# A change to a kernel

A Trainium2 kernel in raw Bass. Each change is traced through the code before it is run; then its result is given, and at the end why.

## The inputs

From the reference program:

~~~python
D_MODEL = 1024
BATCH = 1
SEQ = 512
DEPTH = 2
MEM_LEN = 256
ROPE_THETA = 10000.0
EPS = 1e-6
Q_BLOCK = 128
MAX_POS_OFFSET = 4096
DIFF_HEADS = 8
DIFF_HEAD_DIM = 64
DIFF_V_DIM = 2 * DIFF_HEAD_DIM
DIFF_QK_W = DIFF_HEADS * 2 * DIFF_HEAD_DIM
DIFF_V_W = DIFF_HEADS * DIFF_V_DIM
MLA_HEADS = 8
MLA_Q_LORA = 384
MLA_KV_LORA = 256
MLA_NOPE_DIM = 64
MLA_ROPE_DIM = 32
MLA_V_DIM = 64
MLA_QK_DIM = MLA_NOPE_DIM + MLA_ROPE_DIM
MLA_V_W = MLA_HEADS * MLA_V_DIM
CROSS_HEADS = 4
CROSS_HEAD_DIM = 128
CROSS_W = CROSS_HEADS * CROSS_HEAD_DIM
N_BRANCHES = 3
D_FF = 4 * D_MODEL
IN_SIZES = (DIFF_QK_W, DIFF_QK_W, DIFF_V_W, MLA_Q_LORA, MLA_KV_LORA + MLA_ROPE_DIM, CROSS_W, N_BRANCHES * D_MODEL)
IN_WIDTH = sum(IN_SIZES)
D_MIX = D_MODEL
W_GROUP = D_MIX // 4
HEAD_DIM = 64
ROT_DIM = HEAD_DIM // 4
ROPE_THETA_2 = 500000.0
DSA_HEADS = W_GROUP // HEAD_DIM
IDX_HEADS = 8
IDX_DIM = 32
IDX_ROT = IDX_DIM // 4
DSA_TOPK = 256
NSA_HEADS = W_GROUP // HEAD_DIM
CMP_LEN = 32
def setup_inputs(seed=0):
    out = dict(first_inputs(seed))
    for name, value in second_inputs(seed + 1).items():
        if name != "x":
            out[name + "_2"] = value
    return out
def setup_inputs(seed=0):
    import zlib
    import numpy as np
    out = dict(_drawn_inputs(seed))
    spreads = {}
    factors = {'g_mix': 4.753,
     'b_gate': 8.0,
     'diff_q_gain': 8.0,
     'diff_k_gain': 7.863,
     'diff_lambda': 3.702,
     'diff_out_gain': 7.744,
     'mla_qa_gain': 8.0,
     'mla_kva_gain': 8.0,
     'mla_q_gain': 8.0,
     'mla_k_gain': 8.0,
     'mem_gain': 8.0,
     'cross_q_gain': 8.0,
     'cross_k_gain': 8.0,
     'g_mlp': 2.876,
     'pe_cmp_2': 64.0,
     'norm_w_2': 4.89,
     'w_cmp_k_2': 8.0,
     'w_cmp_v_2': 3.893,
     'pool_scale_2': 8.0}
    for name, (base, spread) in spreads.items():
        noise = np.random.default_rng([zlib.crc32(name.encode()), seed]).standard_normal(out[name].shape)
        drawn = base * np.exp(spread * noise) if base else spread * noise
        out[name] = __import__('jax').numpy.asarray(drawn.astype(out[name].dtype))
    for name, factor in factors.items():
        out[name] = (out[name] * factor).astype(out[name].dtype)
    return out
~~~

## The kernel

This version passes the check below. Parts that the changes do not touch are left out, as marked.

~~~python
from contextlib import ExitStack
import math
import numpy as np
import concourse.bass as bass
from concourse import mybir
F32 = mybir.dt.float32
BF16 = mybir.dt.bfloat16
F32R = mybir.dt.float32r
I32 = mybir.dt.int32
ALU = mybir.AluOpType
ACT = mybir.ActivationFunctionType
AX = mybir.AxisListType
P = 128
SEQ, D, DEPTH, MEM = 512, 1024, 2, 256
TT = SEQ // P
KC = D // P
W512 = 512
EPS = 1e-6
NEG = -1e30
MARK = -3e38
DH, DHD = 8, 64
MH, MQK, MNOPE, MROPE, MV = 8, 96, 64, 32, 64
QLORA, KVLORA = 384, 256
CH, CHD = 4, 128
FF = 4 * D
C_DQ, C_DV, C_LAT, C_XQ, C_GATE = 0, 2048, 3072, 3744, 4256
LATW = QLORA + KVLORA + MROPE
HD2, IH, ID, TOPK = 64, 8, 32, 128
NCMP, CLEN, CSTR = 31, 32, 16
ROT, IROT = 16, 8
A_Q, A_K, A_V, A_QI, A_KI, A_WI = 0, 256, 320, 384, 640, 672
A_W = 680
Z_AGATE, Z_B, Z_BGATE, Z_C = 680, 936, 1588, 1844
B_Q, B_KC, B_VC, B_KS, B_VS, B_KW, B_VW, B_G = 0, 256, 320, 384, 448, 512, 576, 640
B_W = 652
SLOTS = 4
PARTS = 2
def per_slab(g):
    return 2 if g["cols"][1] == W512 // 2 and g["chunks"] % 2 == 0 else 1
def slabs_of(groups):
    return [(name, k) for name, g in groups.items() if g.get("w") is not None for k in range(0, g["chunks"], per_slab(g))]
class Order:
    def __init__(self, groups):
        self.groups = groups
        self.names = list(groups)
        hosts = [n for n in self.names if "inside" not in groups[n]]
        self.half = {n: k % 2 for k, n in enumerate(hosts)}
        self.half |= {n: 1 - self.half[groups[n]["inside"]] for n in self.names if n not in self.half}
    def index(self, name):
        return self.names.index(name)
    def emptied(self, name):
        upto = self.names[:self.index(name) + 1]
        return (sum(self.groups[n]["by"] == "act" for n in upto),
                sum(self.groups[n]["by"] == "dve" for n in upto))
def program(nc, io, out):
    ctx = ExitStack()
    with ctx:
        def sb(name, shape, dt=F32):
            return ctx.enter_context(nc.sbuf_tensor(name, shape, dt))
        def sem(name):
            return ctx.enter_context(nc.semaphore(name))
# ... lines 62 to 69 left out
            "parts": sb("weight_parts", [P, PARTS, 2, W512], F32R),
# ... lines 71 to 86 left out
        for name, where, at, chunks, width in (("memt", "arena_at", 0, KC, MEM), ("ot", "arena_at", 0, 16, SEQ),
                                               ("ut", "arena_at", 0, 16, SEQ), ("latt", "outs_at", 0, 5, SEQ),
                                               ("mrg", "outs_at", 0, KC, SEQ)):
# ... lines 90 to 92 left out
        m["ps"] = ctx.enter_context(nc.psum_tensor("ps", [P, 8, W512], F32))
# ... lines 94 to 109 left out
def prologue(nc, io, m, loaded, x_landed, angles, sines):
# ... lines 111 to 121 left out
    MAGIC = 1.5 * 2 ** 23
    PI = float(np.nextafter(np.float32(math.pi), np.float32(0)))
    with nc.Block() as block:
        @block.sync
        def _(sp):
            sp.dma_start(m["ident"][:], io["c_ident"]).then_inc(loaded, 16)
            sp.dma_start(masks, io["c_masks"]).then_inc(loaded, 16)
            sp.dma_start(freq, io["c_freq"].partition_broadcast(P)).then_inc(loaded, 16)
            with nc.allow_non_contiguous_dma("positions, four bytes each"):
                sp.dma_start(pos_i, io["positions"].rearrange("a (t p) -> p (a t)", p=P)).then_inc(loaded, 16)
            for t in range(2, TT):
                sp.dma_start(m["x"][:, t, :], io["x"][0, t * P:(t + 1) * P, :]).then_inc(x_landed, 16)
        @block.vector
        def _(dve):
# ... lines 136 to 147 left out
            for k, shift in ((0, 0.25), (1, 0.0)):
# ... lines 149 to 154 left out
                v.drain()
                for i, c in enumerate((C1, C2, C3)):
                    v.scalar_tensor_tensor(r, turns, -c, ang if i == 0 else r, ALU.mult, ALU.add)
                    v.drain()
# ... lines 159 to 165 left out
        def _(act):
            for t in range(2):
                act.dma_start(m["x"][:, t, :], io["x"][0, t * P:(t + 1) * P, :]).then_inc(x_landed, 16)
            act.wait_ge(x_landed, 16 * TT)
            for t in range(TT):
                nc.scalar.activation(view(m["arena"], t * D, D), m["x"][:, t, :], ACT.Square, accum_out=m["x_squares"][:, 0, t:t + 1])
            act.wait_ge(angles, 1)
            nc.scalar.activation(rope[:], red, ACT.Sin)
            nc.scalar.drain().then_inc(sines, 1)
LAYER_SEMS = (
    "slab_high", "slab_split",
    "parts_free",
    "high_written",
    "banks_full",
    "act_emptied", "dve_emptied",
    "squares", "squares_used",
    "mean_squares", "roots",
    "small_loaded", "mem_loaded", "lam_dots", "lam_exps",
    "mem_normed", "h_normed", "cross_normed", "latent_normed", "diff_roped", "mla_roped",
    "outs_ready", "gated", "merging_done", "merged_high", "merged",
    "scores", "maxed", "exped", "scaled", "turned", "turned_copied", "weighted", "finished",
    "index_scores", "index_relu", "index_added",
    "a_ready", "b_ready", "blocks_ready", "cmp_done", "cmp_ready", "chosen", "feature_done", "pooled",
    "w_small", "left_turned", "left_split", "h_normed_act", "row_scaled", "row_squares", "x_added", "pool_mixed", "mla_scales",
)
class Layer:
    def __init__(self, nc, m, s, groups, layer):
        self.nc, self.m, self.s, self.groups, self.layer = nc, m, s, groups, layer
        self.order = Order(groups)
        self.slabs = slabs_of(groups)
        self.slab_at = {key: n for n, key in enumerate(self.slabs)}
        self.last = [None, None]
        self.highs = 0
        self.high_by_act = ()
        self.first_wait = {}
    def banks(self, name):
        k = self.order.half[name]
        return self.m["ps"][:, 4 * k:4 * k + 4, :]
    def load_slabs(self, sp):
        for n, (name, k) in enumerate(self.slabs):
            g = self.groups[name]
            if n >= SLOTS:
                sp.wait_ge(self.s["slab_split"], n - SLOTS + 1)
            c0, width = g["cols"]
            r0, per = g.get("row0", 0) + k * P, per_slab(g)
            src = g["w"][bass.ds(self.layer, 1), r0:r0 + per * P, c0:c0 + width]
            sp.dma_start(self.m["ring"][:, n % SLOTS, 0:per * width].rearrange("p (k n) -> p k n", k=per),
                         src.rearrange("a (k p) n -> p (a k) n", p=P)).then_inc(self.s["slab_landed"][n % SLOTS], 16)
    def parts_of(self, n):
        g = self.groups[self.slabs[n][0]]
        width = g["cols"][1] * per_slab(g)
        return (self.m["ring"][:, n % SLOTS, 0:width],) + tuple(self.m["parts"][:, n % PARTS, j, 0:width] for j in range(2))
    def wait_slab(self, eng, n):
        eng.wait_ge(self.s["slab_landed"][n % SLOTS], 16 * (n // SLOTS + 1))
        if n >= PARTS:
            old, k_old = self.slabs[n - PARTS]
            last_of = lambda x: self.groups[x]["chunks"] - per_slab(self.groups[x])
            if k_old == last_of(old):
                eng.wait_ge(self.s["banks_full"], self.order.index(old) + 1)
            else:
                eng.wait_ge(self.s["parts_free"], sum(c < last_of(x) for x, c in self.slabs[:n - PARTS + 1]))
    def split_slabs(self, pool, between=None):
        for n, (name, k) in enumerate(self.slabs):
            if between and k == 0 and name in between:
                between[name]()
            raw, high, low = self.parts_of(n)
            if n not in self.high_by_act:
                self.wait_slab(pool, n)
                self.nc.gpsimd.tensor_tensor(high, raw, self.m["zero"][:].broadcast_to([P, raw.shape[1]]),
                                             ALU.add).then_inc(self.s["slab_high"], 1)
            pool.wait_ge(self.s["slab_high"], n + 1)
            self.nc.gpsimd.tensor_tensor(low, raw, high.bitcast(F32), ALU.subtract).then_inc(self.s["slab_split"], 1)
    def write_slab_highs(self, act, numbers):
        for n in numbers:
            raw, high, _ = self.parts_of(n)
            self.wait_slab(act, n)
            act.wait_ge(self.s["slab_high"], n)
            self.nc.scalar.activation(high, raw, ACT.Copy).then_inc(self.s["slab_high"], 1)
    def emptied(self, eng, name):
        a, d = self.order.emptied(name)
        if a:
            eng.wait_ge(self.s["act_emptied"], a)
        if d:
            eng.wait_ge(self.s["dve_emptied"], d)
    def begin(self, pe, name):
        half = self.order.half[name]
        if self.last[half]:
            self.emptied(pe, self.last[half])
        self.last[half] = name
        if half in self.first_wait:
            pe.wait_ge(*self.first_wait.pop(half))
    def attend(self, pe, A, lo, hi, before_turns=None, projection=None, finished=None):
# ... lines 258 to 260 left out
            def scores():
                self.emptied(pe, first)
                A.scores(lo)
                A.scores(lo + 1)
            self.project(pe, *before_turns, {4: scores})
        else:
            self.emptied(pe, first)
        parts = [(0, A.scores), (3, A.turn), (4, A.weight)]
        for i in range(lo, hi + 1):
            A.round(i, lo, hi, parts, ahead)
            if i == lo:
                self.emptied(pe, max(self.last, key=self.order.index))
        self.first_wait = {0: (self.s["exped"], hi), 1: (self.s["finished"], finished or hi)}
        tail = [lambda i=i: A.round(i, lo, hi, parts) for i in (hi + 1, hi + 2, hi + 3)]
        if projection:
            self.project(pe, *projection, {1 + k: f for k, f in enumerate(tail)})
        else:
            for f in tail:
                f()
    def project(self, pe, name, act, before=None):
        self.begin(pe, name)
        g, banks, parts = self.groups[name], self.banks(name), self.m["parts"]
        width, chunks, at = g["cols"][1], g["chunks"], g.get("at", 0)
        per = per_slab(g)
        for k in range(0, chunks, per):
            n = self.slab_at[name, k]
            if before and k in before:
                before[k]()
            tiles = g.get("tiles", TT) if g["major"] == "token" else width // P
            for i, (a, b) in enumerate(((0, 0), (1, 0), (0, 1))):
                if i != 1:
                    pe.wait_ge(self.s["slab_split" if b else "slab_high"], n + 1)
                for j in range(per):
                    w, h = parts[:, n % PARTS, b, j * width:(j + 1) * width], act[a][:, at + k + j, :]
                    ends = dict(start=k + j == 0 and i == 0, stop=k + j == chunks - 1 and i == 2)
                    for t in range(tiles):
                        cut = slice(t * P, (t + 1) * P)
                        if g["major"] == "token":
                            last = self.nc.tensor.matmul(banks[:, t, 0:width], h[:, cut], w, **ends)
                        else:
                            last = self.nc.tensor.matmul(banks[:, t, :], w[:, cut], h, **ends)
            last.then_inc(self.s["banks_full" if k + per == chunks else "parts_free"], 1)
    def turn(self, pe, name, tiles, per_bank=W512):
        self.begin(pe, name)
        banks = self.banks(name)
        for bank, col, src in tiles:
            width = src.shape[1]
            dst = banks[0:width, bank, col:col + P]
            if width == P:
                last = self.nc.tensor.transpose(dst, src, self.m["ident"][:])
            else:
                last = self.nc.tensor.matmul(dst, src, self.m["ident"][:], start=True, stop=True)
        last.then_inc(self.s["banks_full"], 1)
    def turn_rows(self, pe, names, rows, normed):
        for name in names:
            self.begin(pe, name)
        for t, (signal, count) in enumerate(normed):
            pe.wait_ge(self.s[signal], count)
            for k, name in enumerate(names):
                for c in range(4):
                    src = rows[:, t, (4 * k + c) * P:(4 * k + c + 1) * P]
                    last = pe.transpose(self.banks(name)[:, c, t * P:(t + 1) * P], src, self.m["ident"][:])
                if t == TT - 1:
                    last.then_inc(self.s["banks_full"], 1)
    def add_scaled(self, dve, name, half, scale):
        v, x = self.nc.vector, self.m["x"]
        self.full(dve, name)
        for t in range(TT):
            cols = x[:, t, half * W512:(half + 1) * W512]
            last = v.scalar_tensor_tensor(cols, self.banks(name)[:, t, :], scale[:, t:t + 1], cols, ALU.mult, ALU.add)
        last.then_inc(self.s["dve_emptied"], 1)
    def add_left(self, dve, name, junk, scale=None):
        v, x, sq = self.nc.vector, self.m["x"], self.m["x_squares"]
        if scale is not None:
            self.add_scaled(dve, name, 0, scale)
        else:
            self.full(dve, name)
            v.tensor_tensor(x[:, :, 0:W512], self.banks(name), x[:, :, 0:W512], ALU.add).then_inc(self.s["dve_emptied"], 1)
        v.drain()
        for t in range(TT):
            cols = x[:, t, 0:W512]
            v.scalar_tensor_tensor(junk[:, t, 0:W512], cols, 1.0, cols, ALU.mult, ALU.mult, accum_out=sq[:, 0, t:t + 1])
    def add_right(self, dve, name, times, scale=None):
        v, x = self.nc.vector, self.m["x"]
        self.full(dve, name)
        for t in range(TT):
            cols = x[:, t, W512:]
            if scale is None:
                v.tensor_tensor(cols, self.banks(name)[:, t, :], cols, ALU.add).then_inc(self.s["x_added"], 1)
            else:
                v.scalar_tensor_tensor(cols, self.banks(name)[:, t, :], scale[:, t:t + 1], cols,
                                       ALU.mult, ALU.add).then_inc(self.s["x_added"], 1)
        v.drain().then_inc(self.s["dve_emptied"], 1)
        dve.wait_ge(self.s["row_squares"], times)
    def square_right(self, act, times, junk):
        x, sq = self.m["x"], self.m["x_squares"]
        for t in range(TT):
            act.wait_ge(self.s["x_added"], TT * (times - 1) + t + 1)
            last = self.nc.scalar.activation(junk[:, t, W512:], x[:, t, W512:], ACT.Square, accum_out=sq[:, 1, t:t + 1])
        last.then_inc(self.s["row_squares"], 1)
    def row_scales(self, dve, stat):
        v, sq = self.nc.vector, self.m["x_squares"]
        v.tensor_tensor(stat, sq[:, 0, :], sq[:, 1, :], ALU.add)
        v.drain()
        v.tensor_scalar(stat, stat, 1.0 / D, EPS, ALU.mult, ALU.add).then_inc(self.s["mean_squares"], 1)
    def norm_even(self, dve, stat, roots, rows, dst):
        v = self.nc.vector
        dve.wait_ge(self.s["roots"], roots)
        v.reciprocal(stat, stat).then_inc(self.s["row_scaled"], 1)
        v.drain()
        for t in range(0, TT, 2):
            v.tensor_scalar(dst[:, t, :], rows[:, t, :], stat[:, t:t + 1], None, ALU.mult).then_inc(self.s["h_normed"], 1)
    def norm_odd(self, act, stat, times, rows, dst):
        act.wait_ge(self.s["row_scaled"], times)
        for t in range(1, TT, 2):
            self.nc.scalar.activation(dst[:, t, :], rows[:, t, :], ACT.Copy, scale=stat[:, t:t + 1]).then_inc(self.s["h_normed_act"], 1)
    def full(self, eng, name):
        eng.wait_ge(self.s["banks_full"], self.order.index(name) + 1)
    def write_high(self, name, pieces):
        self.full(self.nc.scalar, name)
        for high, low, src, gain in pieces:
            self.nc.scalar.activation(high, src, ACT.Copy, scale=gain).then_inc(self.s["high_written"], 1)
    def write_low(self, name, pieces, per_bank=1):
        for i, (high, low, src, gain) in enumerate(pieces):
            if i % per_bank == 0:
                self.highs += per_bank
                self.nc.vector.wait_ge(self.s["high_written"], self.highs)
            last = self.nc.vector.scalar_tensor_tensor(low, src, gain, high.bitcast(F32), ALU.mult, ALU.subtract)
        last.then_inc(self.s["dve_emptied"], 1)
class Attention:
    def __init__(self, nc, m, s, units):
        self.nc, self.m, self.s, self.units = nc, m, s, units
    def round(self, i, lo, hi, parts, ahead=0):
        for lag, step in parts:
            if lo + (0 if lag else ahead) <= i - lag < hi:
                step(i - lag)
    def steps(self, lo, hi, *parts, between=None, ahead=0):
        for i in range(lo, hi + max(lag for lag, _ in parts)):
            self.round(i, lo, hi, parts, ahead)
            if between and i in between:
                between[i]()
# ... lines 402 to 416 left out
    def turn(self, u):
        pe, a = self.nc.tensor, self.units[u]
        if "joined" in a:
            pe.wait_ge(self.s["scaled"], a["scaled"])
            pe.wait_ge(self.s["turned_copied"], u - 1)
            for kb in range(0, a["n"], P):
                last = pe.transpose(self.m["ps"][:, 4 + u % 2, kb:kb + P], self.m["probs"][:, u % 3, 0, kb:kb + P], self.m["ident"][:])
            last.then_inc(self.s["turned"], 1)
            return
        if "scaled" in a:
            pe.wait_ge(self.s["scaled"], a["scaled"])
        else:
            pe.wait_ge(self.s["exped"], u + 1)
        if u >= 1:
            pe.wait_ge(self.s["turned_copied"], u)
        for j in range(2):
            for kb in range(0, a["n"], P):
                src = self.m["probs"][:, u % 3, j, kb:min(kb + P, a["n"])]
                width = src.shape[1]
                dst = self.m["ps"][0:width, 4 + j, kb:kb + P]
                if width == P:
                    last = pe.transpose(dst, src, self.m["ident"][:])
                else:
                    last = pe.matmul(dst, src, self.m["ident"][:], start=True, stop=True)
        last.then_inc(self.s["turned"], 1)
# ... lines 442 to 463 left out
    def weight_by_columns(self, u, blocks, rows):
        pe, a = self.nc.tensor, self.units[u]
        if a["room"]:
            pe.wait_ge(self.s["finished"], a["room"])
        for kb in range(blocks):
            for j in range(2):
                last = pe.matmul(self.m["ps"][64 * j:64 * (j + 1), a["bank"], a["i"] * P:(a["i"] + 1) * P],
                                 a["v"][j](kb), self.m["probs_t"][0:rows, u % 2, j, kb * P:(kb + 1) * P],
                                 start=a["first"] and kb == 0, stop=a["last"] and kb == blocks - 1)
        last.then_inc(self.s["weighted"], 1)
# ... lines 474 to 501 left out
    def maximum(self, u):
        dve, a = self.nc.vector, self.units[u]
        dve.wait_ge(self.s["scores"], u + 1)
        out = self.m["negmax"][:, u % 4, :]
        last = dve.tensor_reduce(out, self.m["ps"][:, 2 * (u % 2):2 * (u % 2) + 2, 0:a["n"]],
                                 AX.X, ALU.max, negate=True)
        if a.get("may_be_empty"):
            dve.drain()
            last = dve.tensor_scalar(out, out, 1e20, None, ALU.min)
        last.then_inc(self.s["maxed"], 1)
    def exp(self, u):
        act, a = self.nc.scalar, self.units[u]
        act.wait_ge(self.s["maxed"], u + 1)
        if u >= 3:
            act.wait_ge(self.s["turned"], u - 2)
        for j in range(2):
            last = act.activation(self.m["probs"][:, u % 3, j, 0:a["n"]],
                                  self.m["ps"][:, 2 * (u % 2) + j, 0:a["n"]], ACT.Exp,
                                  bias=self.m["negmax"][:, u % 4, j:j + 1],
                                  accum_out=self.m["rowsum"][:, u % 8, j:j + 1])
        last.then_inc(self.s["exped"], 1)
    def copy(self, u):
        act, a = self.nc.scalar, self.units[u]
        act.wait_ge(self.s["turned"], u + 1)
        if u >= 2:
            act.wait_ge(self.s["weighted"], u - 1)
        rows, width = min(P, a["n"]), max(P, a["n"])
        if "joined" in a:
            act.activation(self.m["probs_t"][:, u % 2, 0, 0:width], self.m["ps"][:, 4 + u % 2, 0:width],
                           ACT.Copy).then_inc(self.s["turned_copied"], 1)
            return
        act.activation(self.m["probs_t"][0:rows, u % 2, :, 0:width], self.m["ps"][0:rows, 4:6, 0:width],
                       ACT.Copy).then_inc(self.s["turned_copied"], 1)
def view(buf, at, *shape):
    size = int(np.prod(shape))
    names = "abcd"[:len(shape)]
    flat = buf[:, at:at + size]
    if len(shape) == 1:
        return flat
    return flat.rearrange(f"p ({' '.join(names)}) -> p {' '.join(names)}",
                          **{n: x for n, x in zip(names[1:], shape[1:])})
class Columns:
    def __init__(self, buf):
        self.buf, self.at = buf, 0
    def take(self, *shape):
        got = view(self.buf, self.at, *shape)
        self.at += int(np.prod(shape))
        assert self.at <= self.buf.shape[1], self.at
        return got
def bc(ap, shape, *axes):
    for a in axes:
        ap = ap.unsqueeze(a)
    return ap.broadcast_to(list(shape))
def block_one(nc, io, m, s, layer):
    tok = lambda w, c0, width, chunks=KC, by="act", **kw: dict(w=w, cols=(c0, width), chunks=chunks, major="token", by=by, **kw)
    feat = lambda w, c0, chunks=KC, by="act", **kw: dict(w=w, cols=(c0, W512), chunks=chunks, major="feature", by=by, **kw)
    turned, parts = dict(by="act"), dict(by="dve")
    w_in = io["w_in"]
    groups = {
        "h_t0": parts, "h_t1": parts, "mem_t": parts,
        "xq": tok(w_in, C_XQ, W512),
        "mk": tok(io["w_mem_kv"], 0, W512, tiles=2), "mv": tok(io["w_mem_kv"], W512, W512, tiles=2),
        "dq0": tok(w_in, 0, W512, by="dve"), "xq_t": dict(turned, inside="dq1"), "mk_t": dict(turned, inside="dq1"),
        "dq1": tok(w_in, W512, W512, by="dve"), "dk0": tok(w_in, 2 * W512, W512, by="dve"), "dk1": tok(w_in, 3 * W512, W512),
        "lat0": tok(w_in, C_LAT, LATW // 2),
        "d_t0": dict(turned, inside="lat1"), "d_t1": dict(turned, inside="lat1"), "d_t2": dict(turned, inside="lat1"),
        "d_t3": dict(turned, inside="lat1"), "lat1": tok(w_in, C_LAT + LATW // 2, LATW // 2),
        "lat_t0": dict(parts, inside="dv0"), "lat_t1": dict(parts, inside="dv0"), "dv0": tok(w_in, C_DV, W512),
        "qb0": tok(io["w_mla_qb"], 0, W512, QLORA // P), "qb1": tok(io["w_mla_qb"], W512, MH * MQK - W512, QLORA // P),
        "kvb0": tok(io["w_mla_kvb"], 0, W512, KVLORA // P, at=3), "kvb1": tok(io["w_mla_kvb"], W512, W512, KVLORA // P, at=3),
        "dv1": tok(w_in, C_DV + W512, W512),
        "m_t0": turned, "m_t1": turned, "m_t2": turned, "m_t3": turned,
    }
    merge_order = ["gate00", "o_t0", "o_t1", "o_t3", "gate01", "y00", "y01", "gate02", "y02"]
    hosts = {"o_t0": "gate01", "o_t1": "gate01", "o_t3": "gate01"}
    merge_order += [f"{kind}1{b}" for b in range(3) for kind in ("gate", "y")]
    y_of = ((io["w_diff_o"], KC, 0), (io["w_mla_o"], 4, 8), (io["w_cross_o"], 4, 12))
    for name in merge_order:
        half, b = int(name[-2]) if name[0] != "o" else 0, int(name[-1])
        if name[0] == "g":
            groups[name] = feat(w_in, C_GATE + b * D + half * W512)
        elif name[0] == "y":
            groups[name] = feat(y_of[b][0], half * W512, y_of[b][1], by="dve", at=y_of[b][2])
        else:
            groups[name] = dict(parts, inside=hosts[name])
    for half in range(2):
        groups[f"wo{half}"] = tok(io["w_out"], half * W512, W512, by="dve")
    groups["h2_t1"] = dict(parts, inside="up00")
    ups = FF // W512 // 2
    for f in range(2):
        for j in range(ups):
            groups[f"up{f}{j}"] = feat(io["w_mlp1"], (f * ups + j) * W512, by="dve")
        for half in range(2):
            groups[f"down{f}{half}"] = tok(io["w_mlp2"], half * W512, W512, FF // P // 2, by="dve", row0=f * FF // 2)
    L = Layer(nc, m, s, groups, layer)
    full = L.full
    mk0, mv0 = L.slab_at["mk", 0], L.slab_at["mv", 0]
    highs_mk, highs_mv = range(mk0 + 3, mv0 + 1), range(mv0 + 4, mv0 + KC)
    led = ("dq1", "dk0", "dk1")
    L.high_by_act = set(highs_mk) | set(highs_mv) | {L.slab_at[name, 0] + k for name in led for k in range(KC)}
    x, ht, arena, outs, ps, ident = m["x"], m["ht"], m["arena"], m["outs"], m["ps"], m["ident"]
    qk = view(arena, 0, TT, 2048)
    qkt = view(arena, 8192, 16, SEQ)
    dv = view(arena, 16384, TT, D)
    memx = view(arena, 8192, 2, D)
    memt, latt, ot, mrg, ut = m["memt"], m["latt"], m["ot"], m["mrg"], m["ut"]
    xq = view(arena, 12288, TT, W512)
    mk = view(arena, 14336, 2, W512)
    hn = view(arena, 16384, TT, D)
    xqt = view(arena, 16384, CH, SEQ)
    mkt = view(arena, 18432, CH, MEM)
    mv = view(arena, 19456, 2, W512)
    qm = view(arena, 0, TT, MH, MQK)
    km = view(arena, 3072, TT, MH, MQK)
    vm = view(arena, 6144, TT, MH, MV)
# ... lines 617 to 646 left out
    FINISHED = U2 + MH // 2
# ... lines 648 to 666 left out
    A = Attention(nc, m, s, units)
# ... lines 668 to 687 left out
    n_small = 16 * len(small)
    def four(name, dst, at, gains, width=SEQ):
        return [(dst[0][:, at + c, :], dst[1][:, at + c, :], L.banks(name)[:, c, 0:width], gains(at + c)) for c in range(4)]
    col = lambda buf: (lambda k: buf[:, k:k + 1])
# ... lines 692 to 699 left out
    with nc.Block() as block:
        @block.sync
        def _(sp):
            sp.dma_start(memx, io["mem"].rearrange("a (t p) d -> p (a t) d", p=P)).then_inc(s["mem_loaded"], 16)
            L.load_slabs(sp)
        @block.gpsimd
        def _(pool):
            def scale_mla():
                pool.wait_ge(s["mla_scales"], 1)
                for src, st in ((qm, st_qm), (km, st_km)):
                    for t in range(TT):
                        nc.gpsimd.tensor_tensor(src[:, t], src[:, t], bc(st[:, t, :], [P, MH, MQK], 2),
                                                ALU.mult).then_inc(s["mla_roped"], 1)
            L.split_slabs(pool, {"gate00": scale_mla})
        @block.tensor
        def _(pe):
            def when_emptied(first, second):
                return {0: lambda: L.emptied(pe, first), 4: lambda: L.emptied(pe, second)}
# ... lines 718 to 725 left out
            def turn_xq():
                pe.wait_ge(s["cross_normed"], 1)
                L.turn(pe, "xq_t", [(h, t * P, xq[:, t, h * P:(h + 1) * P]) for h in range(CH) for t in range(TT)])
            def turn_mk():
                L.turn(pe, "mk_t", [(h, t * P, mk[:, t, h * P:(h + 1) * P]) for h in range(CH) for t in range(2)])
            def turn_latent(k):
                L.emptied(pe, "lat1")
                chunks = range(4) if k == 0 else (4,)
                lat_chunk = lambda t, c: latq[:, t, c * P:(c + 1) * P] if c < 3 else latkv[:, t, (c - 3) * P:(c - 2) * P]
                L.turn(pe, f"lat_t{k}", [(c % 4, t * P, lat_chunk(t, c)) for c in chunks for t in range(TT)])
            def turn_diff(k):
                pe.wait_ge(s["diff_roped"], 1)
                L.turn(pe, f"d_t{k}", [(c, t * P, qk[:, t, (4 * k + c) * P:(4 * k + c + 1) * P]) for c in range(4) for t in range(TT)])
# ... lines 739 to 754 left out
            def turn_out(k):
                if k == 0:
                    pe.wait_ge(s["outs_ready"], 1)
                src, off = ((od, 0), (od, 4 * P), None, (oc, 0))[k]
                L.turn(pe, f"o_t{k}", [(c, t * P, src[:, t, off + c * P:off + (c + 1) * P]) for c in range(4) for t in range(TT)])
# ... lines 760 to 762 left out
            for name in merge_order[1:]:
                if name[0] == "g":
                    L.project(pe, name, ht, woven.get(name))
                elif name[0] == "y":
                    L.project(pe, name, ot, woven.get(name) or {0: made[name[-1]]})
            L.project(pe, "wo0", mrg, {4 * k: lambda k=k: pe.wait_ge(s["merged"], k + 1) for k in range(2)})
            def turn_x(banks, at):
                for t in range(TT):
                    for c in range(4):
                        last = pe.transpose(banks[:, c, t * P:(t + 1) * P], x[:, t, at + c * P:at + (c + 1) * P], ident[:])
                return last
            def turn_left():
                L.emptied(pe, "wo0")
                turn_x(L.banks("wo0"), 0).then_inc(s["left_turned"], 1)
            def turn_right():
                L.begin(pe, "h2_t1")
                turn_x(L.banks("h2_t1"), W512).then_inc(s["banks_full"], 1)
            L.project(pe, "wo1", mrg, {3: turn_left})
            for f in range(2):
                for j in range(ups):
                    if f == j == 0:
                        L.project(pe, "up00", ht, {0: lambda: pe.wait_ge(s["left_split"], 1), 2: turn_right,
                                                   4: lambda: L.emptied(pe, "h2_t1")})
                    else:
# ... lines 787 to 791 left out
        def _(act):
            a = nc.scalar
            emptied, root = s["act_emptied"], [0]
            def load_small(which):
                with nc.allow_non_contiguous_dma("vectors of a layer, four bytes each"):
                    for dst, src in which:
                        act.dma_start(dst, src).then_inc(s["small_loaded"], 16)
            load_small(small[:2])
            def roots(buf):
                root[0] += 1
                act.wait_ge(s["mean_squares"], root[0])
                a.activation(buf, buf, ACT.Sqrt).then_inc(s["roots"], 1)
            squares = [0]
            def square(name, tiles=TT):
                if squares[0]:
                    act.wait_ge(s["squares_used"], squares[0])
                squares[0] += 1
                a.activation(sq[:, 0:tiles * W512].rearrange("p (t n) -> p t n", t=tiles), L.banks(name)[:, 0:tiles, :],
                             ACT.Square).then_inc(s["squares"], 1)
            def empty(name, dst, tiles=4, width=W512):
                full(act, name)
                a.activation(dst, L.banks(name)[:, 0:tiles, 0:width], ACT.Copy).then_inc(emptied, 1)
            def scaled(name, pieces):
                full(act, name)
                for dst, bank, rows, width, gain in pieces:
                    last = a.activation(dst, L.banks(name)[0:rows, bank, 0:width], ACT.Copy, scale=gain)
                last.then_inc(emptied, 1)
# ... lines 819 to 888 left out
            def round_out(u):
                act.wait_ge(s["weighted"], u + 1)
                h, i = units[u]["pair"], units[u]["i"]
                a.activation(od[:, i, h * P:(h + 1) * P], ps[:, 6 + u % 2, 0:P], ACT.Copy,
                             scale=m["recip"][:, u % 8, 0:1]).then_inc(s["finished"], 1)
# ... lines 894 to 898 left out
            def round_high(u):
                if units[u]["closing"]:
                    act.wait_ge(s["weighted"], u + 1)
                    a.activation(ot[0][:, 8 + units[u]["pair"], :], ps[:, units[u]["bank"], :], ACT.Copy).then_inc(s["high_written"], 1)
            A.steps(U2, U3, (3, A.copy), (0, A.exp), (4, round_high))
            roots(st_o)
            for name in merge_order:
# ... lines 906 to 917 left out
                elif name[-1] == "2":
                    half = int(name[-2])
                    act.wait_ge(s["merging_done"], half + 1)
                    a.activation(mrg[0][:, 4 * half:4 * half + 4, :], merging, ACT.Copy).then_inc(s["merged_high"], 1)
            act.wait_ge(s["left_turned"], 1)
            for high, low, src, gain in left:
                a.activation(high, src, ACT.Copy, scale=gain).then_inc(s["high_written"], 1)
# ... lines 925 to 940 left out
        def _(dve):
            v = nc.vector
            norm, used = [0], [0]
            def rstd(buf, sizes):
                v.drain()
                for part, size in sizes:
                    last = v.tensor_scalar(part, part, 1.0 / size, EPS, ALU.mult, ALU.add)
                last.then_inc(s["mean_squares"], 1)
                norm[0] += 1
                dve.wait_ge(s["roots"], norm[0])
                v.reciprocal(buf, buf)
                v.drain()
            def sum_squares(dst, src, junk):
                v.scalar_tensor_tensor(junk, src, 1.0, src, ALU.mult, ALU.mult, accum_out=dst)
            def head_sums(dst, tiles, heads, width):
                used[0] += 1
                dve.wait_ge(s["squares"], used[0])
                v.tensor_reduce(dst, sq[:, 0:tiles * heads * width].rearrange("p (t h d) -> p t h d", t=tiles, h=heads),
                                AX.X, ALU.add).then_inc(s["squares_used"], 1)
# ... lines 960 to 1024 left out
                def sums():
                    v.tensor_tensor(y1, y1, turns[0], ALU.subtract)
                    v.tensor_tensor(y2, y2, turns[1], ALU.add)
                    v.drain()
                    v.tensor_tensor(dst, dst, bc(stat, [P, TT, 8, DHD], 3), ALU.mult)
                    v.drain()
# ... lines 1031 to 1093 left out
            def square_mla(t, which):
                (src, st), squared = both[which], squared_of[which]
                v.tensor_tensor(squared, src[:, t:t + 2], src[:, t:t + 2], ALU.mult)
                v.drain()
                v.tensor_reduce(st[:, t:t + 2, :], squared, AX.X, ALU.add)
                v.drain()
            def mean_mla():
                v.tensor_scalar(st_both, st_both, 1.0 / MQK, EPS, ALU.mult, ALU.add).then_inc(s["mean_squares"], 1)
                norm[0] += 1
            def rstd_mla():
                dve.wait_ge(s["roots"], norm[0])
                v.reciprocal(st_both, st_both)
                v.drain()
                v.tensor_scalar(st_qm, st_qm, MQK ** -0.5, None, ALU.mult)
                v.drain().then_inc(s["mla_scales"], 1)
            pieces = [lambda t=t: square_mla(t, 1) for t in range(0, TT, 2)]
            pieces += [mean_mla, rstd_mla]
# ... lines 1111 to 1117 left out
            def round_low(u):
                if units[u]["closing"]:
                    chunk = 8 + units[u]["pair"]
                    L.highs += 1
                    dve.wait_ge(s["high_written"], L.highs)
                    v.tensor_tensor(ot[1][:, chunk, :], ps[:, units[u]["bank"], :], ot[0][:, chunk, :].bitcast(F32),
                                    ALU.subtract).then_inc(s["finished"], 1)
# ... lines 1125 to 1158 left out
            for high, low, src, gain in left:
                L.highs += 1
                dve.wait_ge(s["high_written"], L.highs)
                last = v.scalar_tensor_tensor(low, src, gain, high.bitcast(F32), ALU.mult, ALU.subtract)
            last.then_inc(s["left_split"], 1)
            L.add_right(dve, "wo1", 1)
            sqs = m["x_squares"]
# ... lines 1166 to 1171 left out
            for f in range(2):
# ... lines 1173 to 1176 left out
                                    ALU.subtract).then_inc(s["dve_emptied"], 1)
                if f == 0:
                    for half in range(2):
                        L.add_scaled(dve, f"down{f}{half}", half, st_h)
            v.drain()
            L.add_left(dve, "down10", hn, st_h)
            L.add_right(dve, "down11", 2, st_h)
def block_two(nc, io, m, s, layer):
    w_in, x, ht, arena, outs, ps, ident = io["w_in_2"], m["x"], m["ht"], m["arena"], m["outs"], m["ps"], m["ident"]
    tok = lambda w, c0, width, by="act": dict(w=w, cols=(c0, width), chunks=KC, major="token", by=by)
    feat = lambda c0, width=W512: dict(w=w_in, cols=(c0, width), chunks=KC, major="feature", by="act")
    turned, by_dve = dict(by="act"), dict(by="dve")
    wo = lambda half: tok(io["w_out_2"], half * W512, W512, "dve")
    groups = {
        "h_t0": by_dve, "h_t1": by_dve,
        "za0": tok(w_in, 0, A_W // 2), "za1": tok(w_in, A_W // 2, A_W // 2),
        "zb0": tok(w_in, Z_B, B_W // 2), "zb1": tok(w_in, Z_B + B_W // 2, B_W // 2),
        "a_t0": turned, "a_t1": turned, "ix10": turned, "ix11": turned,
        "ag": feat(Z_AGATE, 256), "b_t0": turned, "b_t1": turned, "ix20": turned, "ix21": turned,
        "bg": feat(Z_BGATE, 256), "cmp": turned, "f0": feat(Z_C), "ix30": turned, "ix31": turned,
        "f1": feat(Z_C + W512), "f2": feat(Z_C + 2 * W512), "cmp_t": turned,
        "pool": by_dve, "wo0": wo(0), "wo1": wo(1),
    }
    L = Layer(nc, m, s, groups, layer)
    full = L.full
    ar = Columns(arena)
    za, zb = ar.take(TT, A_W), ar.take(TT, B_W)
    qat, kat, qit, kit, qbt = ar.take(2, SEQ), ar.take(SEQ), ar.take(2, SEQ), ar.take(SEQ), ar.take(2, SEQ)
    kst, kwt = ar.take(SEQ), ar.take(SEQ)
    kcv_at = ar.at
    kcv = ar.take(SEQ)
    blocks = ar.take(CLEN, NCMP)
    kcmp, vcmp, kcmpt = ar.take(2, HD2), ar.take(2 * HD2), ar.take(NCMP)
    relu_at = ar.at
    relu = ar.take(2, 4, SEQ)
    pads = [view(arena, at, 2, 16 + SEQ) for at in (relu_at + 2048, relu_at + 2048 + 1056, kcv_at)]
    fresh = [view(arena, relu_at + SEQ * k, SEQ) for k in range(2)]
    score, work = ar.take(SEQ), ar.take(SEQ)
    chosen = ar.take(TT * 256).bitcast(BF16).rearrange("p (t n) -> p t n", t=TT)
    dup = ar.take(4, TT, P)
    fm = view(outs, 0, 16, SEQ)
    hn = view(outs, 0, TT, D)
    junk = view(arena, 0, TT, D)
# ... lines 1220 to 1251 left out
    A = Attention(nc, m, s, units)
    U = len(units)
# ... lines 1254 to 1268 left out
    with nc.Block() as block:
        @block.sync
        def _(sp):
            L.load_slabs(sp)
        @block.gpsimd
        def _(pool):
            nc.gpsimd.memset(pool_w, 0.0).then_inc(s["w_small"], 1)
            L.split_slabs(pool)
        @block.tensor
        def _(pe):
# ... lines 1279 to 1283 left out
            def index_scores(i, quad):
                name = f"ix{i}{quad}"
                L.begin(pe, name)
                for r in range(4):
                    last = t_.matmul(L.banks(name)[:, r, 0:(i + 1) * P], qit[32 * r:32 * r + 32, quad, i * P:(i + 1) * P],
                                     kit[32 * r:32 * r + 32, 0:(i + 1) * P], start=True, stop=True)
                last.then_inc(s["banks_full"], 1)
            pe.wait_ge(s["a_ready"], 1)
            L.turn(pe, "a_t0", [(b, t * P, src) for t in range(TT) for b, src in enumerate(
# ... lines 1293 to 1308 left out
            for j in range(CLEN):
                for b, r in enumerate(rows):
                    last = t_.matmul(L.banks("cmp")[0:NCMP, b, 0:HD2], blocks[r, j, :], wcmp[r, j, :],
                                     start=j == 0, stop=j == CLEN - 1)
            last.then_inc(s["banks_full"], 1)
            L.project(pe, "f0", ht)
            index_scores(3, 0)
# ... lines 1316 to 1320 left out
            t_.matmul(L.banks("cmp_t")[:, 0, 0:NCMP], kcmp[0:NCMP].rearrange("p a e -> p (a e)"), ident[0:NCMP, 0:NCMP],
                      start=True, stop=True).then_inc(s["banks_full"], 1)
            L.attend(pe, A, 0, U, finished=4)
            pe.wait_ge(s["pooled"], 1)
            L.begin(pe, "pool")
            for k in range(2):
                last = t_.matmul(L.banks("pool")[:, k, :], pool_w[:, k, :], fm[:, 12 + k, :], start=True, stop=True)
            last.then_inc(s["banks_full"], 1)
            L.project(pe, "wo0", mixed, {0: lambda: pe.wait_ge(s["finished"], 4), 6: lambda: pe.wait_ge(s["pool_mixed"], 1)})
            L.project(pe, "wo1", mixed)
        @block.scalar
        def _(act):
            a = nc.scalar
            done = s["act_emptied"]
            def load_small(which):
                with nc.allow_non_contiguous_dma("vectors of a layer, four bytes each"):
                    for dst, src in which:
                        act.dma_start(dst, src).then_inc(s["small_loaded"], 16)
            load_small(small[:1])
            def empty(name, pieces):
                full(act, name)
                for dst, src, func, scale in pieces:
                    last = a.activation(dst, src, func, scale=scale)
                last.then_inc(done, 1)
            def relu_of(w):
                i, quad = index[w]
                name = f"ix{i}{quad}"
                full(act, name)
                if w >= 2:
                    act.wait_ge(s["index_added"], w - 1)
                a.activation(relu[:, w % 2, :, 0:(i + 1) * P], L.banks(name)[:, :, 0:(i + 1) * P], ACT.Relu,
                             scale=ID ** -0.5).then_inc(done, 1)
# ... lines 1353 to 1356 left out
            for k in range(2):
                L.write_high(f"h_t{k}", split[k])
            act.wait_ge(s["w_small"], 1)
            load_small(small[1:])
            for name, dst, at, width in (("za0", za, 0, A_W // 2), ("za1", za, A_W // 2, A_W // 2), ("zb0", zb, 0, B_W // 2), ("zb1", zb, B_W // 2, B_W // 2)):
# ... lines 1362 to 1386 left out
        def _(dve):
            v = nc.vector
            def rotate(x1, x2, cos, sin, shape):
                a_, b_ = (view(tmp, 1024 * k, *shape)[0:x1.shape[0]] for k in range(2))
                v.tensor_tensor(a_, x2, sin, ALU.mult)
                v.tensor_tensor(b_, x1, sin, ALU.mult)
                v.drain()
                v.tensor_tensor(x1, x1, cos, ALU.mult)
                v.tensor_tensor(x2, x2, cos, ALU.mult)
                v.drain()
                v.tensor_tensor(x1, x1, a_, ALU.subtract)
                v.tensor_tensor(x2, x2, b_, ALU.add)
                v.drain()
            def rotate_heads(buf, at, heads, width, half, table):
                hv = buf[:, :, at:at + heads * width].rearrange("p t (h d) -> p t h d", h=heads)
                shape = (TT, heads, half)
                cs = [bc(rope2[:, :, table + k * half:table + (k + 1) * half], (P,) + shape, 2) for k in range(2)]
                rotate(hv[:, :, :, 0:half], hv[:, :, :, half:2 * half], cs[0], cs[1], shape)
# ... lines 1405 to 1491 left out
            def piece(k):
                v.drain()
                ops[k]()
                if k == n_pool - 1:
                    v.drain().then_inc(s["pooled"], 1)
            assert len(ops) <= U - 2
            v.drain()
            def close(n):
                unit = units[n]
                if unit["closing"]:
                    dve.wait_ge(s["weighted"], n + 1)
                    chunk, new = unit["chunk"], fresh[unit["pair"]]
                    v.tensor_tensor(new, ps[:, unit["bank"], :], fm[:, chunk, :], ALU.mult)
                    v.drain()
                    v.tensor_copy(mixed[0][:, chunk, :], new)
                    v.drain()
                    v.tensor_tensor(mixed[1][:, chunk, :], new, mixed[0][:, chunk, :].bitcast(F32),
                                    ALU.subtract).then_inc(s["finished"], 1)
            A.steps(0, U, (0, A.maximum), (1, A.scale), (4, close), between={2 + k: lambda k=k: piece(k) for k in range(len(ops))})
            def mix_in(src, at, chunks):
                v.drain()
                v.tensor_copy(mixed[0][:, at:at + chunks, :], src)
                v.drain()
                return v.tensor_tensor(mixed[1][:, at:at + chunks, :], src, mixed[0][:, at:at + chunks, :].bitcast(F32), ALU.subtract)
# ... lines 1516 to 1519 left out
            last.then_inc(s["dve_emptied"], 1)
            mix_in(fm[:, 14:16, :], 6, 2).then_inc(s["pool_mixed"], 1)
            L.add_left(dve, "wo0", junk)
            L.add_right(dve, "wo1", 1)
# ... lines 1524 to 1528 left out
        def _(sp):
            sp.dma_start(gain, io["final_norm_w_2"].partition_broadcast(P)).then_inc(loaded, 16)
            for t in range(TT):
                sp.wait_ge(tables, t + 1)
                sp.dma_start(out[0, t * P:(t + 1) * P, :], y[:, t, :]).then_inc(stored, 16)
            sp.wait_ge(stored, 16 * TT)
        @block.scalar
        def _(act):
            act.wait_ge(angles, 2)
            nc.scalar.activation(st, st, ACT.Sqrt).then_inc(sines, 1)
        @block.vector
        def _(dve):
            v = nc.vector
            v.tensor_tensor(st, m["x_squares"][:, 0, :], m["x_squares"][:, 1, :], ALU.add)
            v.drain()
            v.tensor_scalar(st, st, 1.0 / D, EPS, ALU.mult, ALU.add).then_inc(angles, 1)
            dve.wait_ge(sines, 2)
            v.reciprocal(st, st)
            v.drain()
            dve.wait_ge(loaded, 5 * 16)
            for t in range(TT):
                v.scalar_tensor_tensor(y[:, t, :], x[:, t, :], st[:, t:t + 1], gain, ALU.mult, ALU.mult).then_inc(tables, 1)
# ... lines 1551 to 1560 left out
    def rope2(pos, half):
        inv = (500000.0 ** (-np.arange(half, dtype=f) / f(half)).astype(np.float64)).astype(f)
        ang = pos.astype(f)[:, None] * inv[None, :]
        return np.concatenate([np.cos(ang), np.sin(ang)], axis=1).astype(f)
# ... lines 1565 to 1574 left out
_INS = ["x", "mem", "positions", "g_mix", "w_in", "b_gate", "diff_q_gain", "diff_k_gain", "diff_lambda",
# ... lines 1576 to 1579 left out
def kernel(**inputs):
# ... lines 1581 to 1583 left out
    arrays, io = {}, {}
    given = {name: np.ascontiguousarray(inputs[name]) for name in _INS}
    for name, a in {**given, **constants()}.items():
        arrays[f"in_{name}"] = a
        io[name] = nc.dram_tensor(f"in_{name}", a.shape, mybir.dt.from_np(a.dtype), kind="ExternalInput").ap()
    out = nc.dram_tensor("out", (1, SEQ, D), F32, kind="ExternalOutput").ap()
# ... lines 1590 to 1593 left out
~~~

## The check

Each version is built for the chip and then run in the instruction-level simulator with its race detector on. The run must end, and the outputs must be finite and agree with the reference within bounds. A version can fail by a data race, a semaphore race, a deadlock, NaN or inf, wrong values, a read of memory that it has not written, or a refusal by the build. The simulator fills memory that was never written with NaN and refuses most reads of bytes that still belong to an earlier tile.

## Change 1, to the kernel above

~~~diff
--- before.py
+++ after.py
@@ -186,7 +186,7 @@
     "scores", "maxed", "exped", "scaled", "turned", "turned_copied", "weighted", "finished",
     "index_scores", "index_relu", "index_added",
     "a_ready", "b_ready", "blocks_ready", "cmp_done", "cmp_ready", "chosen", "feature_done", "pooled",
-    "w_small", "left_turned", "left_split", "h_normed_act", "row_scaled", "row_squares", "x_added", "pool_mixed", "mla_scales",
+    "w_small", "left_turned", "left_split", "h_normed_act", "row_scaled", "row_squares", "x_added", "tile_full", "pool_mixed", "mla_scales",
 )
 class Layer:
     def __init__(self, nc, m, s, groups, layer):
@@ -287,6 +287,9 @@
             if before and k in before:
                 before[k]()
             tiles = g.get("tiles", TT) if g["major"] == "token" else width // P
+            if "by_tile" in g and k + per == chunks:
+                self.last_slab_by_tile(pe, g, n, k, banks, act).then_inc(self.s["banks_full"], 1)
+                break
             for i, (a, b) in enumerate(((0, 0), (1, 0), (0, 1))):
                 if i != 1:
                     pe.wait_ge(self.s["slab_split" if b else "slab_high"], n + 1)
@@ -300,6 +303,15 @@
                         else:
                             last = self.nc.tensor.matmul(banks[:, t, :], w[:, cut], h, **ends)
             last.then_inc(self.s["banks_full" if k + per == chunks else "parts_free"], 1)
+    def last_slab_by_tile(self, pe, g, n, k, banks, act):
+        pe.wait_ge(self.s["slab_split"], n + 1)
+        for t in range(TT):
+            for i, (a, b) in enumerate(((0, 0), (1, 0), (0, 1))):
+                w, h = self.m["parts"][:, n % PARTS, b, 0:W512], act[a][:, g.get("at", 0) + k, t * P:(t + 1) * P]
+                last = self.nc.tensor.matmul(banks[:, t, 0:W512], h, w, start=False, stop=i == 2)
+            if t < TT - 1:
+                last.then_inc(self.s["tile_full"], 1)
+        return last
     def turn(self, pe, name, tiles, per_bank=W512):
         self.begin(pe, name)
         banks = self.banks(name)
@@ -342,9 +354,12 @@
             v.scalar_tensor_tensor(junk[:, t, 0:W512], cols, 1.0, cols, ALU.mult, ALU.mult, accum_out=sq[:, 0, t:t + 1])
     def add_right(self, dve, name, times, scale=None):
         v, x = self.nc.vector, self.m["x"]
-        self.full(dve, name)
         for t in range(TT):
             cols = x[:, t, W512:]
+            if t < TT - 1:
+                dve.wait_ge(self.s["tile_full"], (TT - 1) * (times - 1) + t + 1)
+            else:
+                self.full(dve, name)
             if scale is None:
                 v.tensor_tensor(cols, self.banks(name)[:, t, :], cols, ALU.add).then_inc(self.s["x_added"], 1)
             else:
@@ -585,14 +600,15 @@
         else:
             groups[name] = dict(parts, inside=hosts[name])
     for half in range(2):
-        groups[f"wo{half}"] = tok(io["w_out"], half * W512, W512, by="dve")
+        groups[f"wo{half}"] = tok(io["w_out"], half * W512, W512, by="dve", **(dict(by_tile=True) if half else {}))
     groups["h2_t1"] = dict(parts, inside="up00")
     ups = FF // W512 // 2
     for f in range(2):
         for j in range(ups):
             groups[f"up{f}{j}"] = feat(io["w_mlp1"], (f * ups + j) * W512, by="dve")
         for half in range(2):
-            groups[f"down{f}{half}"] = tok(io["w_mlp2"], half * W512, W512, FF // P // 2, by="dve", row0=f * FF // 2)
+            groups[f"down{f}{half}"] = tok(io["w_mlp2"], half * W512, W512, FF // P // 2, by="dve", row0=f * FF // 2,
+                                         **(dict(by_tile=True) if f and half else {}))
     L = Layer(nc, m, s, groups, layer)
     full = L.full
     mk0, mv0 = L.slab_at["mk", 0], L.slab_at["mv", 0]
@@ -1195,7 +1211,7 @@
         "ag": feat(Z_AGATE, 256), "b_t0": turned, "b_t1": turned, "ix20": turned, "ix21": turned,
         "bg": feat(Z_BGATE, 256), "cmp": turned, "f0": feat(Z_C), "ix30": turned, "ix31": turned,
         "f1": feat(Z_C + W512), "f2": feat(Z_C + 2 * W512), "cmp_t": turned,
-        "pool": by_dve, "wo0": wo(0), "wo1": wo(1),
+        "pool": by_dve, "wo0": wo(0), "wo1": dict(wo(1), by_tile=True),
     }
     L = Layer(nc, m, s, groups, layer)
     full = L.full
~~~

### Trace

1. The diff, hunk by hunk.
- `LAYER_SEMS` gains `"tile_full"`.
- `project` gains a branch for groups with `"by_tile"` on the last slab. It calls `last_slab_by_tile`, puts `banks_full` on the result and breaks.
- `last_slab_by_tile` is new. It waits on `slab_split`, then runs matmuls tile by tile, adding 1 to `tile_full` after tiles 0 to 2.
- `add_right` replaces its leading `full` with a per-tile wait: `tile_full` for t = 0..2, `banks_full` for t = 3.
- Block one tags `wo1` and `down11`; block two tags `wo1`.

2. Does the key reach exactly the groups that `add_right` consumes? Printed calls are `L.add_right(dve, "wo1", 1)` and `L.add_right(dve, "down11", 2, st_h)` in block one, and `L.add_right(dve, "wo1", 1)` in block two. In block one the key is present for `half` = 1 of `wo`, and for `f and half`, which is only `down11`. Block one's `tok` accepts `**kw`, while block two's does not, and there `dict(wo(1), by_tile=True)` wraps the result. The three producers match the three consumers.

3. Counts on `tile_full`. Block one, `wo1`: PE increments after t = 0, 1, 2, giving 1, 2, 3. DVE waits for `3*0 + t + 1` = 1, 2, 3. `down11`: PE reaches 4, 5, 6, and DVE waits for `3*1 + t + 1` = 4, 5, 6. Block two uses 1, 2, 3 again with `times` = 1. This needs a reset between blocks. The reset code is left out, but `x_added` is waited on as `TT * (times - 1) + t + 1` with the same `times`, so it needs the same reset, and both names sit in `LAYER_SEMS`. All increments come from one engine on matmuls, which the Trainium skill's TensorE page says start and complete in program order. No wait can be met by the wrong increment.

4. Which slab does the branch take? Width is 512, so `per_slab` returns 1. For `wo1`, chunks = 8, so k = 0..6 take the old path and k = 7 the new one. For `down11`, chunks = 16 and the branch is at k = 15. `before[k]` runs ahead of the branch, so `{3: turn_left}` still fires at k = 3. The old path increments `parts_free` for each k short of the last; the break skips only the last increment, which the new line replaces by `banks_full`. `wait_slab` expects `banks_full` for a group's final slab and `parts_free` otherwise, so the slot accounting is unchanged.

5. Is the high part ready? The old code waited for `slab_high` n+1 and later `slab_split` n+1; the new code waits only for the latter. In `split_slabs` the low of slab n is issued after `pool.wait_ge(self.s["slab_high"], n + 1)`, on a high written by Pool or by ACT. So `slab_split` at n+1 follows the completed high of n, with ACT's write covered through Pool's wait. The wait closes the ordering for both parts. Pool does not depend on this PE position for slab n, since its slot wait concerns slab n-2, whose matmuls have already been issued; no cycle arises.

6. The arithmetic. The old loop does (high,high), (low act, high weight), (high act, low weight), each across four tiles. The new one does the same three products inside each tile. Operands: `act[a][:, at + k, t*P:(t+1)*P]` as stationary and `parts[:, n % PARTS, b, 0:512]` as moving, output `banks[:, t, 0:512]`, the same as the token branch with j = 0. `start=False` is right because k = 0, i = 0 opened each bank; k is 7 or 15 here. `stop=i == 2` closes each bank at its last product. No sum is lost or repeated.

7. Bank conflict between DVE and PE? Tile t occupies one 2 KiB bank (512 fp32). When `tile_full` reaches 1, bank 0 has received its third product and PE moves to bank 1, so DVE reads bank 0. After 2, DVE reads bank 1 while PE writes 2; after 3, DVE reads bank 2 while PE writes 3. Bank 3 is read only after `full`. The PSUM page makes the collision unit bank by quadrant, and the engines are on different banks. A slow DVE stays behind and never ahead.

8. Reuse of those banks. `up00` is the next host and takes the opposite half, while `h2_t1`, inside it, takes `wo1`'s half. `turn_right` calls `L.begin`, which waits for `wo1` to be emptied, and that count comes from `v.drain().then_inc(self.s["dve_emptied"], 1)` after all four adds. `turn_left` inside `wo1` uses `wo0`'s banks, in the other half. That closes it.

9. Earlier writes to `x[:, t, 512:]`. The one later PE reader, `turn_right`, is behind the same `dve_emptied`. For `down11`, the prior right-half update is on DVE, and `v.drain()` precedes `add_left`. `st_h` was already used by `add_left`. ACT reads x only after `x_added`, tile by tile.

10. Does the early `x_added` let ACT write scratch over operands PE is still reading? `square_right` writes `junk[:, t, 512:]`, formerly after the whole projection and now during its last slab. In block one, `ut` is 16 chunks of 512 placed at arena 0, high and low apparently 16384 columns, and `hn` starts at 16384. DVE's `add_left(dve, "down10", hn, st_h)` already writes `hn` while `down11` runs. In block two, `add_left(dve, "wo0", junk)` writes left halves of arena 0..4095 during `wo1`, so that scratch is shown clear of `mixed` at least there. The ACT calls naming `junk`, the scratch for block one's `wo1`, and `mixed`'s placement are left out, so this cannot be fully closed; no printed line shows an overlap.

11. `x_squares[:, 1, t]` is rewritten by ACT a little sooner. Its former reader runs on DVE and completes before the scales that the later adds consume. The new adds are behind that chain, so the order stands.

12. Weighing. Counts, products, slot accounting and banks all agree. The riskiest new access is DVE's read of bank t while PE still accumulates its neighbours, closed by `dve.wait_ge(self.s["tile_full"], (TT - 1) * (times - 1) + t + 1)` and PE completion order. What remains is ACT's earlier scratch write in unprinted lines, a possible data race without evidence. The forecast is a pass.

Verdict before the run: it passes the check (chance of passing: 88 in 100).

### Result

The version passed the check. It also gave the right result on a Trainium2 chip.

## Why change 1 passed

A near version deadlocked:

~~~text
DeadlockException: Deadlock detected!
simulate(): machine quiescent with 39 timeline(s) still parked — deadlock:
  core 0 I-10006: parked on SemWait { wait: SyncWait { sync_type: semaphore, id: 157, ant_name: Some("x_added"), wait_mode: sem_ge_imm, wait_value: Some(4), wait_reg: None }, receive_overhead_ns: 8 }
  core 0 I-10849: parked on SemWait { wait: SyncWait { sync_type: semaphore, id: 110, ant_name: Some("banks_full"), wait_mode: sem_ge_imm, wait_value: Some(47), wait_reg: None }, receive_overhead_ns: 7 }
[cut]
~~~

From that version to this one:

~~~diff
--- before.py
+++ after.py
@@ -289,5 +289,5 @@
             tiles = g.get("tiles", TT) if g["major"] == "token" else width // P
             if "by_tile" in g and k + per == chunks:
-                last = self.last_slab_by_tile(pe, g, n, k, banks, act)
+                self.last_slab_by_tile(pe, g, n, k, banks, act).then_inc(self.s["banks_full"], 1)
                 break
             for i, (a, b) in enumerate(((0, 0), (1, 0), (0, 1))):
@@ -308,5 +308,5 @@
         for t in range(TT):
             for i, (a, b) in enumerate(((0, 0), (1, 0), (0, 1))):
-                w, h = self.m["parts"][:, n % PARTS, b, 0:W512], act[a][:, k, t * P:(t + 1) * P]
+                w, h = self.m["parts"][:, n % PARTS, b, 0:W512], act[a][:, g.get("at", 0) + k, t * P:(t + 1) * P]
                 last = self.nc.tensor.matmul(banks[:, t, 0:W512], h, w, start=False, stop=i == 2)
             if t < TT - 1:
~~~

The easiest place to break is the hand-off at the end of the last slab. The `break` in `project` leaves the slab loop before `last.then_inc(self.s["banks_full" if k + per == chunks else "parts_free"], 1)`. The new branch must therefore increment `banks_full` itself, and `self.last_slab_by_tile(pe, g, n, k, banks, act).then_inc(self.s["banks_full"], 1)` does so on the fourth tile's last matmul.

The near version only bound that matmul to `last`, and then `break` skipped the increment. Its message fits. Block one lists `wo1` as group 47, so `full` waits for `banks_full` 47, one of the parked waits. `add_right` has then made three adds, `x_added` stops at 3, and `square_right` stays parked at 4. The engine of I-10849 is not printed: it may be `add_right`'s DVE wait, or Pool's wait in `wait_slab` for the second slab of `up00`, which also wants `banks_full` 47. The missing increment starves both. The second differing line is inert here, since the tagged groups have no `at` and the default is 0.

The earlier reads hold too. `tile_full` is attached to the third product of tiles 0 to 2, and the TensorE page says matmuls complete in program order. DVE thus reads finished bank t while PE writes a later bank, which meets the PSUM page's bank rule. `pe.wait_ge(self.s["slab_split"], n + 1)` covers both weight parts.

The trace in hindsight. The forecast was right. Step 4 decided it: it saw that the break skips the shared increment and that the new line replaces it. Steps 3 and 7 close the tile counts and banks. Step 9's "ACT reads x only after `x_added`" is false for the whole kernel: the prologue's ACT Square reads `m["x"]` after `x_landed`; it holds for `square_right`. Step 3's reset between blocks and step 10's scratch placement rested on left-out lines. The pass shows no race in the simulator there, and the separate chip run gave the right result. Step 8 covered bank reuse after block one's `wo1` only, not after `down11` or block two's `wo1`. Step 11's link through scales fits `down11` alone, since both `wo1` adds take no scale; there the order rests on DVE's own program order, because ACT writes `sq[:, 1, t]` only after `x_added`.

To carry over. When a special-case branch leaves a loop by `break`, list the semaphore increments below it in the loop body and check that the branch makes each one its waiters count on.
